# A change to a kernel

A Trainium2 kernel in Tile. Each change is traced through the code before it is run; then its result is given, and at the end why.

## The inputs

From the reference program:

~~~python
D_MODEL = 1024
BATCH = 1
SEQ = 1024
DEPTH = 1
N_META = 16
CHUNK = 128
META_PAD = (-N_META) % CHUNK
RET_HEADS = 8
RET_DK = 64
RET_DV = 128
RET_QK_W = RET_HEADS * RET_DK
RET_V_W = RET_HEADS * RET_DV
MLA_HEADS = 8
MLA_Q_RANK = 384
MLA_KV_RANK = 256
MLA_NOPE = 64
MLA_ROPE = 32
MLA_DV = 64
MLA_QK = MLA_NOPE + MLA_ROPE
D_FF = ((-(-8 * D_MODEL // 3) + 255) // 256) * 256
ROPE_BASE = 10000.0
RMS_EPS = 1e-6
GN_EPS = 1e-5
SPLIT_SIZES = (RET_QK_W, RET_QK_W, RET_V_W, RET_V_W, MLA_Q_RANK, MLA_KV_RANK, MLA_ROPE, D_MODEL, D_MODEL)
SPLIT_IDX = tuple(int(s) for s in np.cumsum(SPLIT_SIZES)[:-1])
D_IN = int(sum(SPLIT_SIZES))
kernel_name = "hybrid_retention_mla_gated_encoder"
_drawn_inputs = setup_inputs
def setup_inputs(seed: int = 0) -> dict:
    key = jax.random.key(seed)
    ks = jax.random.split(key, 24)
    f32 = jnp.float32
    def nrm(k, shape, fan_in):
        return jax.random.normal(k, shape, f32) * (fan_in ** -0.5)
    def gain(k, shape):
        return 1.0 + 0.02 * jax.random.normal(k, shape, f32)
    h_idx = jnp.arange(RET_HEADS, dtype=f32)
    gamma = 1.0 - 2.0 ** (-5.0 - h_idx)
    decay_base = jnp.log(-jnp.log(gamma))
    return {
        'x': jax.random.normal(ks[0], (BATCH, SEQ, D_MODEL), f32),
        'meta_tokens': jax.random.normal(ks[1], (N_META, D_MODEL), f32),
        'norm_mix_w': gain(ks[2], (DEPTH, D_MODEL)),
        'w_in': nrm(ks[3], (DEPTH, D_MODEL, D_IN), D_MODEL),
        'ret_decay_fwd': decay_base[None] + 0.05 * jax.random.normal(ks[4], (DEPTH, RET_HEADS), f32),
        'ret_decay_bwd': decay_base[None] + 0.05 * jax.random.normal(ks[5], (DEPTH, RET_HEADS), f32),
        'ret_gn_w': gain(ks[6], (DEPTH, RET_V_W)),
        'w_ret_out': nrm(ks[7], (DEPTH, RET_V_W, D_MODEL), RET_V_W),
        'mla_q_norm_w': gain(ks[8], (DEPTH, MLA_Q_RANK)),
        'w_uq': nrm(ks[9], (DEPTH, MLA_Q_RANK, MLA_HEADS * MLA_QK), MLA_Q_RANK),
        'mla_kv_norm_w': gain(ks[10], (DEPTH, MLA_KV_RANK)),
        'w_uk': nrm(ks[11], (DEPTH, MLA_KV_RANK, MLA_HEADS * MLA_NOPE), MLA_KV_RANK),
        'w_uv': nrm(ks[12], (DEPTH, MLA_KV_RANK, MLA_HEADS * MLA_DV), MLA_KV_RANK),
        'w_mla_out': nrm(ks[13], (DEPTH, MLA_HEADS * MLA_DV, D_MODEL), MLA_HEADS * MLA_DV),
        'w_o': nrm(ks[14], (DEPTH, D_MODEL, D_MODEL), D_MODEL),
        'norm_ffn_w': gain(ks[15], (DEPTH, D_MODEL)),
        'w_ffn_gate': nrm(ks[16], (DEPTH, D_MODEL, D_FF), D_MODEL),
        'w_ffn_up': nrm(ks[17], (DEPTH, D_MODEL, D_FF), D_MODEL),
        'w_ffn_down': nrm(ks[18], (DEPTH, D_FF, D_MODEL), D_FF),
        'norm_final_w': gain(ks[19], (D_MODEL,)),
    }
def setup_inputs(seed=0):
    import zlib
    import numpy as np
    out = dict(_drawn_inputs(seed))
    spreads = {}
    factors = {'norm_mix_w': 3.718,
     'ret_gn_w': 7.971,
     'mla_q_norm_w': 8.0,
     'mla_kv_norm_w': 8.0,
     'norm_ffn_w': 12.805,
     'norm_final_w': 8.057}
    for name, (base, spread) in spreads.items():
        noise = np.random.default_rng([zlib.crc32(name.encode()), seed]).standard_normal(out[name].shape)
        drawn = base * np.exp(spread * noise) if base else spread * noise
        out[name] = __import__('jax').numpy.asarray(drawn.astype(out[name].dtype))
    for name, factor in factors.items():
        out[name] = (out[name] * factor).astype(out[name].dtype)
    return out
~~~

## The kernel

This version passes the check below.

~~~python
from contextlib import ExitStack
import numpy as np
import concourse.bass as bass
import concourse.tile as tile
from concourse import mybir
from concourse.masks import make_identity
F32 = mybir.dt.float32
F32R = mybir.dt.float32r
AF = mybir.ActivationFunctionType
ALU = mybir.AluOpType
AX = mybir.AxisListType
PSUM = bass.MemoryType.PSUM
DRAM = bass.MemoryType.DRAM
P = 128
D = 1024
S = 1024
NM = 16
L = S + NM
H = 8
DFF = 2816
NF = DFF // P
KT = D // P
NB = S // P
EPS = 1e-6
GN_EPS = 1e-5
RCH = ((0, 512), (512, 512))
ACH = ((0, 348), (348, 346), (694, 346))
FG = ((0, 6), (6, 6), (12, 5), (17, 5))
C_MIX, C_FFN, C_FIN, C_GN, C_QN, C_KVN = 0, 8, 16, 24, 32, 35
NCOL = 37
def build(nc, tc, A, out, stop=None, dbg=None):
    top = ExitStack()
    pe, act, dve, pool = nc.tensor, nc.scalar, nc.vector, nc.gpsimd
    count = [0]
    def mk(pl, shape, tag, dt=F32):
        count[0] += 1
        return pl.tile(list(shape), dt, tag=tag, name=f"{tag}_{count[0]}")
    def sb(ctx, name, bufs=1, side=None, space=None):
        kw = {"reuse_waits": "tile"}
        if side:
            kw["side"] = side
        if space is not None:
            kw["space"] = space
            if space == DRAM:
                kw = {"space": space}
        return ctx.enter_context(tc.tile_pool(name=name, bufs=bufs, **kw))
    load = nc.sync.dma_start
    store = nc.sync.dma_start
    def f(t):
        return t.bitcast(F32)
    cp = sb(top, "const")
    dram = sb(top, "scratch", space=DRAM)
    ident = mk(cp, (P, P), "ident")
    make_identity(nc, ident)
    ones = mk(cp, (P, 1), "ones")
    pool.memset(ones, 1.0)
    eps_c = mk(cp, (P, 1), "eps")
    pool.memset(eps_c, EPS)
    gneps_c = mk(cp, (P, 1), "gneps")
    pool.memset(gneps_c, GN_EPS)
    cols = mk(cp, (P, NCOL), "cols")
    load(cols, A["cols"])
    rstd = mk(cp, (P, NB + 1), "rstd")
    rst2 = mk(cp, (P, NB + 1), "rst2")
    z_d = mk(dram, (H, P, S), "z_d")
    r_d = mk(dram, (KT, P, S), "r_d")
    s_d = mk(dram, (KT, P, S), "s_d")
    o_d = mk(dram, (4, P, S), "o_d")
    l_d = mk(dram, (H, NB, P), "l_d")
    def column(c):
        return cols[:, c : c + 1]
    def weights(pl, src, n, tag="w"):
        raw = mk(pl, (P, n), tag + "r")
        load(raw, src)
        hi = mk(pl, (P, n), tag + "h", F32R)
        lo = mk(pl, (P, n), tag + "l", F32R)
        act.copy(hi, raw)
        dve.tensor_sub(lo, raw, f(hi))
        return hi, lo
    def mm3(ps, sh, sl, mh, ml, start, stop):
        pe.matmul(ps, sh, mh, start=start, stop=False)
        pe.matmul(ps, sh, ml, start=False, stop=False)
        pe.matmul(ps, sl, mh, start=False, stop=stop)
    def gemm(ps, w, xs, kt, lo, n):
        wh, wl = w
        for k in range(kt):
            ks = slice(k * P, (k + 1) * P)
            xh, xl = xs[k]
            mm3(ps, wh[:, ks], wl[:, ks], xh[:, lo : lo + n], xl[:, lo : lo + n], k == 0, k == kt - 1)
    def token_sums(ps, sq, lo, blocks):
        for b in blocks:
            n = P if b < NB else NM
            pe.matmul(ps[:n, b : b + 1], sq[:, b * P - lo : b * P - lo + n], ones, start=True, stop=True)
    def both(fn, blocks):
        fn(P, slice(blocks[0], min(blocks[-1] + 1, NB)))
        if blocks[-1] == NB:
            fn(NM, slice(NB, NB + 1))
    def spread(pspool, tag, dst, col, blocks, lo=0, engine=None):
        for g in range(0, len(blocks), 4):
            bl = blocks[g : g + 4]
            ps = mk(pspool, (P, 512), tag)
            w = 0
            for b in bl:
                n = P if b < NB else NM
                pe.matmul(ps[:, w : w + n], col[:n, b : b + 1].broadcast_to([n, P]), ident[:n, :n], start=True, stop=True)
                w += n
            s0 = bl[0] * P - lo
            act.copy(dst[:, s0 : s0 + w], ps[:, :w])
    right = ExitStack()
    with ExitStack() as c1:
        wp = sb(c1, "w1", 3)
        up = sb(c1, "u")
        rbp = sb(c1, "rb")
        pm = sb(c1, "ps_mm", 4, space=PSUM)
        pc = sb(c1, "ps_core", 1, space=PSUM)
        uh = [mk(up, (P, L), f"uh{k}", F32R) for k in range(KT)]
        ul = [mk(up, (P, L), f"ul{k}", F32R) for k in range(KT)]
        u = list(zip(uh, ul))
        rstd_b = mk(rbp, (P, L), "rstd_b")
        with ExitStack() as c2:
            tb = sb(c2, "tables")
            dec = mk(tb, (P, 2 * H), "dec")
            dmat = [mk(tb, (P, P), f"dmat{h}") for h in range(H)]
            tf = [mk(tb, (P, P), f"tf{p}") for p in range(4)]
            tbk = [mk(tb, (P, P), f"tbk{p}") for p in range(4)]
            kwf = mk(tb, (P, H), "kwf")
            kwb = mk(tb, (P, H), "kwb")
            kwm = mk(tb, (P, H), "kwm")
            gch = mk(tb, (P, H), "gch")
            cosf = mk(tb, (P, L), "cosf")
            sinf = mk(tb, (P, L), "sinf")
            c3 = ExitStack()
            cw = sb(c3, "start", 1)
            cw2 = sb(c3, "start2", 2)
            idx = mk(cw, (P, 4 * P + 3), "idx")
            def rv_weights(p):
                return [weights(wp, A["w_rv"][p, :, i * 1024 : (i + 1) * 1024], 1024) for i in range(2)]
            def rv_block(ps, w, b, ks, n):
                for k in ks:
                    wh, wl = w[k // 4]
                    c = slice((k % 4) * 256, (k % 4) * 256 + 256)
                    t = slice(b * P, b * P + n)
                    mm3(ps[:n, :256], uh[k][:, t], ul[k][:, t], wh[:, c], wl[:, c], k == 0, k == KT - 1)
            def rv_out(v, ps, b, n):
                act.mul(v[:n, b, :], ps[:n, :256], rstd[:n, b : b + 1])
            ssa = mk(cw, (P, L), "ssa")
            ssb = mk(cw, (P, L), "ssb")
            w_rv0 = None
            early = [mk(pm, (P, 512), "mm") for _ in range(4)]
            for k in range(KT):
                xk = mk(cw2, (P, L), "xk")
                load(xk, A["xT"][k])
                if k == 0:
                    w_rv0 = rv_weights(0)
                act.mul(uh[k], xk, column(C_MIX + k))
                dve.scalar_tensor_tensor(ul[k], xk, column(C_MIX + k), f(uh[k]), ALU.mult, ALU.subtract)
                acc = ssa if k % 2 == 0 else ssb
                if k < 2:
                    act.square(acc, xk)
                else:
                    sq = mk(cw2, (P, L), "sq")
                    act.square(sq, xk)
                    pool.tensor_add(acc, acc, sq)
                for b in range(4):
                    rv_block(early[b], w_rv0, b, [k], P)
            pool.tensor_add(ssa, ssa, ssb)
            ps = mk(pc, (P, 512), "tr")
            token_sums(ps, ssa, 0, range(NB + 1))
            def fin(n, bs):
                act.activation(rst2[:n, bs], ps[:n, bs], AF.Sqrt, bias=eps_c[:n], scale=1.0 / D)
                dve.reciprocal(rstd[:n, bs], rst2[:n, bs])
                dve.tensor_mul(rst2[:n, bs], rstd[:n, bs], rstd[:n, bs])
            both(fin, range(NB + 1))
            spread(pc, "u", rstd_b, rstd, list(range(NB + 1)))
            load(idx, A["idx"])
            load(dec, A["dec"].broadcast_to([P, 2 * H]))
            load(cosf, A["cR"])
            load(sinf, A["sR"])
            dve.tensor_mul(cosf, cosf, rstd_b)
            dve.tensor_mul(sinf, sinf, rstd_b)
            act.activation(dec, dec, AF.Exp)
            dve.tensor_scalar(dec, dec, -1.0, None, ALU.mult)
            ip, im = idx[:, 0:P], idx[:, P : 2 * P]
            rowf, rowb = idx[:, 2 * P : 3 * P], idx[:, 3 * P : 4 * P]
            for h in range(H):
                lf, lb = dec[:, h : h + 1], dec[:, H + h : H + h + 1]
                t = mk(cw2, (P, P), "dt")
                dve.tensor_scalar(t, ip, lf, None, ALU.mult)
                dve.scalar_tensor_tensor(t, im, lb, t, ALU.mult, ALU.add)
                act.activation(t, t, AF.Exp)
                dve.tensor_scalar(dmat[h], t, 0.125, None, ALU.mult)
                act.activation(kwf[:, h : h + 1], idx[:, 4 * P : 4 * P + 1], AF.Exp, scale=lf)
                act.activation(kwb[:, h : h + 1], idx[:, 4 * P + 1 : 4 * P + 2], AF.Exp, scale=lb)
                act.activation(kwm[:NM, h : h + 1], idx[:NM, 4 * P + 2 : 4 * P + 3], AF.Exp, scale=lf[:NM])
                hs = slice((h % 2) * 64, (h % 2) * 64 + 64)
                act.activation(tf[h // 2][hs], rowf[hs], AF.Exp, scale=lf[hs])
                act.activation(tbk[h // 2][hs], rowb[hs], AF.Exp, scale=lb[hs])
            act.activation(gch[0:64], dec[0:64, 0:H], AF.Exp, scale=float(P))
            act.activation(gch[64:128], dec[64:128, H : 2 * H], AF.Exp, scale=float(P))
            dve.tensor_scalar(kwf, kwf, 0.125, None, ALU.mult)
            dve.tensor_scalar(kwb, kwb, 0.125, None, ALU.mult)
            dve.tensor_scalar(kwm[:NM], kwm[:NM], 0.125, None, ALU.mult)
            c3.close()
            cw = sb(c2, "core", 1)
            cw2 = sb(c2, "core2", 2)
            def project_v(p):
                v = mk(cw2, (P, NB + 1, 256), "v")
                w = w_rv0 if p == 0 else rv_weights(p)
                for b in range(NB + 1):
                    n = P if b < NB else NM
                    if p == 0 and b < 4:
                        t = early[b]
                    else:
                        t = mk(pm, (P, 512), "mm")
                        rv_block(t, w, b, range(KT), n)
                    rv_out(v, t, b, n)
                return v
            def project_rope(m, dst, chunks):
                w = weights(wp, A["w_in"][m], D)
                for lo, n in chunks:
                    ps = mk(pm, (P, 512), "mm")
                    gemm(ps[:, :n], w, u, KT, lo, n)
                    sw = mk(cw2, (P, 512), "sw")
                    for a, b in ((0, 32), (32, 0), (64, 96), (96, 64)):
                        act.copy(sw[a : a + 32, :n], ps[b : b + 32, :n])
                    c = slice(lo, lo + n)
                    dve.tensor_mul(dst[:, c], ps[:, :n], cosf[:, c])
                    dve.tensor_mul(sw[:, :n], sw[:, :n], sinf[:, c])
                    pool.tensor_add(dst[:, c], dst[:, c], sw[:, :n])
            def project_gate(m, dst):
                w = weights(wp, A["w_in"][m], D)
                for lo, n in RCH:
                    ps = mk(pm, (P, 512), "mm")
                    gemm(ps, w, u, KT, lo, n)
                    t = mk(cw2, (P, 512), "sw")
                    dve.tensor_mul(t, ps, rstd_b[:, lo : lo + n])
                    act.activation(dst[:, lo : lo + n], t, AF.Silu)
            def core(p, v, rq, rk, sil):
                kw = mk(cw, (P, NB, 2, P), "kw")
                km = mk(cw, (P, 2, 64), "km")
                for g in range(2):
                    ps = mk(pc, (P, 4, P), "tr")
                    for c in range(4):
                        pe.transpose(ps[:, c, :], rk[:, (4 * g + c) * P : (4 * g + c + 1) * P], ident)
                    for h in range(2):
                        hh = 2 * p + h
                        src = ps[:, :, h * 64 : h * 64 + 64]
                        act.mul(kw[:, 4 * g : 4 * g + 4, h, 0:64], src, kwf[:, hh : hh + 1])
                        dve.tensor_scalar(kw[:, 4 * g : 4 * g + 4, h, 64:128], src, kwb[:, hh : hh + 1], None, ALU.mult)
                ps = mk(pc, (P, 4, P), "tr")
                pe.transpose(ps[:NM, 0, :], rk[:, S:L], ident)
                for h in range(2):
                    hh = 2 * p + h
                    act.mul(km[:NM, h, :], ps[:NM, 0, h * 64 : h * 64 + 64], kwm[:NM, hh : hh + 1])
                for h in range(2):
                    hh = 2 * p + h
                    hs = slice(h * 64, h * 64 + 64)
                    vs = slice(h * P, (h + 1) * P)
                    qw = mk(cw2, (P, NB, P), "qw")
                    rq3 = rq[hs].rearrange("p (c i) -> p c i", i=P)
                    pool.tensor_mul(qw[0:64], rq3, tf[p][hs].unsqueeze(1).broadcast_to([64, NB, P]))
                    pool.tensor_mul(qw[64:128], rq3, tbk[p][hs].unsqueeze(1).broadcast_to([64, NB, P]))
                    st = mk(cw2, (P, NB, P), "st")
                    um = mk(pc, (P, 4, P), "tr")
                    pe.matmul(um[:64, 0, :], km[:NM, h, :], v[:NM, NB, vs], start=True, stop=True)
                    act.copy(st[0:64, 0, :], um[:64, 0, :])
                    pool.memset(st[64:128, NB - 1, :], 0.0)
                    ups = [mk(pc, (P, 4, P), f"u{'' if g == 0 else 1}") for g in range(2)]
                    for c in range(NB):
                        pe.matmul(ups[c // 4][:, c % 4, :], kw[:, c, h, :], v[:, c, vs], start=True, stop=True)
                    g64f, g64b = gch[0:64, hh : hh + 1], gch[64:128, hh : hh + 1]
                    for c in range(NB - 1):
                        dve.scalar_tensor_tensor(
                            st[0:64, c + 1, :], st[0:64, c, :], g64f, ups[c // 4][0:64, c % 4, :], ALU.mult, ALU.add)
                        b = NB - 1 - c
                        dve.scalar_tensor_tensor(
                            st[64:128, b - 1, :], st[64:128, b, :], g64b, ups[b // 4][64:128, b % 4, :], ALU.mult, ALU.add)
                    for g in range(2):
                        sc = mk(pc, (P, 4, P), "tr")
                        for c in range(4):
                            t = slice((4 * g + c) * P, (4 * g + c + 1) * P)
                            pe.matmul(sc[:, c, :], rk[hs, t], rq[hs, t], start=True, stop=True)
                        a = mk(cw2, (P, 4, P), "a")
                        dve.tensor_mul(a, sc, dmat[hh].unsqueeze(1).broadcast_to([P, 4, P]))
                        y = mk(pc, (P, 4, P), "y")
                        for c in range(4):
                            b = 4 * g + c
                            pe.matmul(y[:, c, :], a[:, c, :], v[:, b, vs], start=True, stop=False)
                            pe.matmul(y[:, c, :], qw[:, b, :], st[:, b, :], start=False, stop=True)
                        bn = mk(cw2, (P, 4, 6), "bn")
                        mv = mk(cw2, (P, 4, 2), "mv")
                        sd = mk(cw2, (P, 4), "sd")
                        for c in range(4):
                            dve.bn_stats(bn[:, c, :], y[:, c, :])
                            dve.bn_aggr(mv[:, c, :], bn[:, c, :])
                        act.activation(sd, mv[:, :, 1], AF.Sqrt, bias=gneps_c)
                        dve.reciprocal(sd, sd)
                        yn = mk(cw2, (P, 4, P), "yn")
                        for c in range(4):
                            dve.tensor_scalar(yn[:, c, :], y[:, c, :], mv[:, c, 0:1], sd[:, c : c + 1], ALU.subtract, ALU.mult)
                        yt = mk(pc, (P, 4, P), "tr")
                        for c in range(4):
                            pe.transpose(yt[:, c, :], yn[:, c, :], ident)
                        zt = mk(cw2, (P, 4 * P), "zt")
                        dve.scalar_tensor_tensor(
                            zt, yt.rearrange("p c i -> p (c i)"), column(C_GN + hh), sil[h][:, g * 512 : g * 512 + 512],
                            ALU.mult, ALU.mult)
                        store(z_d[hh, :, g * 512 : g * 512 + 512], zt)
            for p in range(4):
                v = project_v(p)
                rq = mk(cw2, (P, S), "rq")
                rk = mk(cw2, (P, L), "rk")
                project_rope(p, rq, RCH)
                project_rope(4 + p, rk, ACH)
                sil = []
                for h in range(2):
                    t = mk(cw, (P, S), f"sil{h}")
                    project_gate(8 + 2 * p + h, t)
                    sil.append(t)
                core(p, v, rq, rk, sil)
        with ExitStack() as c2:
            gp = sb(c2, "gates", 2)
            zp = sb(c2, "z")
            z = []
            for k in range(KT):
                raw = mk(gp, (P, S), "zraw")
                load(raw, z_d[k])
                zh = mk(zp, (P, S), f"zh{k}", F32R)
                zl = mk(zp, (P, S), f"zl{k}", F32R)
                act.copy(zh, raw)
                pool.tensor_sub(zl, raw, f(zh))
                z.append((zh, zl))
            def gate(m, lo, n):
                ps = mk(pm, (P, 512), "mm")
                gemm(ps, m, u, KT, lo, n)
                t = mk(gp, (P, 512), "gt")
                dve.tensor_mul(t, ps, rstd_b[:, lo : lo + n])
                g = mk(gp, (P, 512), "g", F32)
                act.activation(g, t, AF.Sigmoid)
                return g
            for m in range(KT):
                w = weights(wp, A["w_in"][24 + m], D)
                for lo, n in RCH:
                    store(s_d[m, :, lo : lo + n], gate(w, lo, n))
            for m in range(KT):
                w = weights(wp, A["w_in"][16 + m], D)
                wo = weights(wp, A["w_ro"][m], D)
                for lo, n in RCH:
                    g = gate(w, lo, n)
                    ps = mk(pm, (P, 512), "mm")
                    gemm(ps, wo, z, KT, lo, n)
                    dve.tensor_mul(g, ps, g)
                    store(r_d[m, :, lo : lo + n], g)
        ap = sb(right, "latent", 1, side="right")
        cq = [(mk(ap, (P, S), f"cqh{k}", F32R), mk(ap, (P, S), f"cql{k}", F32R)) for k in range(3)]
        ckv = [(mk(ap, (P, L), f"ckh{k}", F32R), mk(ap, (P, L), f"ckl{k}", F32R)) for k in range(2)]
        krh, krl = mk(ap, (48, L), "krh", F32R), mk(ap, (48, L), "krl", F32R)
        vt = mk(ap, (P, NB + 1, H, P), "vt", F32R)
        sq_c = mk(ap, (P, NB + 1), "sq_c")
        skv_c = mk(ap, (P, NB + 1), "skv_c")
        with ExitStack() as c2:
            lp = sb(c2, "lat", 1)
            def latent(m0, nk, dst, chunks, cw0, width, col, post, blocks):
                ss = mk(lp, (P, width), "ss")
                for k in range(nk):
                    w = weights(wp, A["w_in"][m0 + k], D)
                    for lo, n in chunks:
                        c = slice(lo, lo + n)
                        ps = mk(pm, (P, 512), "mm")
                        gemm(ps[:, :n], w, u, KT, lo, n)
                        hi, low = dst[k]
                        act.mul(hi[:, c], ps[:, :n], column(cw0 + k))
                        dve.scalar_tensor_tensor(low[:, c], ps[:, :n], column(cw0 + k), f(hi)[:, c], ALU.mult, ALU.subtract)
                        if k == 0:
                            act.square(ss[:, c], ps[:, :n])
                        else:
                            t = mk(lp, (P, 512), "lsq")
                            act.square(t[:, :n], ps[:, :n])
                            pool.tensor_add(ss[:, c], ss[:, c], t[:, :n])
                ps = mk(pc, (P, 512), "tr")
                token_sums(ps, ss, 0, blocks)
                def fin(n, bs):
                    dve.scalar_tensor_tensor(col[:n, bs], ps[:n, bs], 1.0 / (nk * P), rst2[:n, bs], ALU.mult, ALU.mult)
                    act.activation(col[:n, bs], col[:n, bs], AF.Sqrt, bias=eps_c[:n])
                    dve.reciprocal(col[:n, bs], col[:n, bs])
                    dve.scalar_tensor_tensor(col[:n, bs], col[:n, bs], post, rstd[:n, bs], ALU.mult, ALU.mult)
                both(fin, blocks)
            latent(35, 2, ckv, ACH, C_KVN, L, skv_c, 1.0, range(NB + 1))
            wkr = weights(wp, A["w_kr"], KT * 48)
            for lo, n in ACH:
                c = slice(lo, lo + n)
                ps = mk(pm, (P, 512), "mm")
                for k in range(KT):
                    ks = slice(k * 48, (k + 1) * 48)
                    mm3(ps[:48, :n], wkr[0][:, ks], wkr[1][:, ks], uh[k][:, c], ul[k][:, c], k == 0, k == KT - 1)
                cm, sm = mk(lp, (NM, 348), "cm"), mk(lp, (NM, 348), "sm")
                load(cm[:, :n], A["cM"][:NM, c])
                load(sm[:, :n], A["sM"][:NM, c])
                kr = mk(lp, (48, 348), "kr")
                pool.memset(kr, 0.0)
                k1, k2 = mk(lp, (NM, 348), "k1"), mk(lp, (NM, 348), "k2")
                dve.tensor_mul(k1[:, :n], ps[0:16, :n], rstd_b[0:16, c])
                dve.tensor_mul(k2[:, :n], ps[32:48, :n], rstd_b[32:48, c])
                ta, tb_ = mk(lp, (NM, 348), "ta"), mk(lp, (NM, 348), "tb")
                dve.tensor_mul(ta[:, :n], k1[:, :n], cm[:, :n])
                dve.tensor_mul(tb_[:, :n], k2[:, :n], sm[:, :n])
                dve.tensor_sub(kr[0:16, :n], ta[:, :n], tb_[:, :n])
                ta, tb_ = mk(lp, (NM, 348), "ta"), mk(lp, (NM, 348), "tb")
                dve.tensor_mul(ta[:, :n], k1[:, :n], sm[:, :n])
                dve.tensor_mul(tb_[:, :n], k2[:, :n], cm[:, :n])
                dve.tensor_add(kr[32:48, :n], ta[:, :n], tb_[:, :n])
                act.copy(krh[:, c], kr[:, :n])
                dve.tensor_sub(krl[:, c], kr[:, :n], f(krh)[:, c])
            latent(32, 3, cq, RCH, C_QN, S, sq_c, 96.0**-0.5, range(NB))
            wuv = weights(wp, A["w_uv"], D)
            for b in range(NB + 1):
                n = P if b < NB else NM
                t = slice(b * P, b * P + n)
                ps = mk(pm, (P, 512), "mm")
                for k in range(2):
                    ks = slice(k * 512, (k + 1) * 512)
                    mm3(ps[:n], ckv[k][0][:, t], ckv[k][1][:, t], wuv[0][:, ks], wuv[1][:, ks], k == 0, k == 1)
                ps3 = ps[:n].rearrange("p (h d) -> p h d", d=64)
                act.mul(vt[:n, b, :, 0:64], ps3, skv_c[:n, b : b + 1])
                dve.scalar_tensor_tensor(
                    vt[:n, b, :, 64:128], ps3, skv_c[:n, b : b + 1], f(vt)[:n, b, :, 0:64], ALU.mult, ALU.subtract)
    with ExitStack() as c1:
        qk = sb(c1, "qk", 2)
        wa = sb(c1, "wa", 2)
        ps_s = sb(c1, "ps_s", 4, space=PSUM)
        ps_t = sb(c1, "ps_t", 2, space=PSUM)
        ps_o = sb(c1, "ps_o", 1, space=PSUM)
        ps_m = sb(c1, "ps_m", 1, space=PSUM)
        qr_d = [[mk(dram, (P, S), f"qr{i}{j}") for j in range(2)] for i in range(2)]
        with ExitStack() as c2:
            rp = sb(c2, "rope", 1)
            rp2 = sb(c2, "rope2", 2)
            wx = [weights(wa, A["w_uq"][4 + i], 384, "q") for i in range(2)]
            for lo, n in RCH:
                c = slice(lo, lo + n)
                cm, sm = mk(rp, (P, 512), "qcm"), mk(rp, (P, 512), "qsm")
                load(cm, A["cM"][:, c])
                load(sm, A["sM"][:, c])
                xx = []
                for i in range(2):
                    ps = mk(ps_m, (P, 512), "m")
                    gemm(ps, wx[i], cq, 3, lo, n)
                    t = mk(rp, (P, 512), f"x{i}")
                    act.copy(t, ps)
                    xx.append(t)
                for i in range(2):
                    ta, tb_ = mk(rp, (P, 512), "ra"), mk(rp, (P, 512), "rb_")
                    dve.tensor_mul(ta, xx[i], cm)
                    pool.tensor_mul(tb_, xx[1 - i], sm)
                    (dve.tensor_add if i else dve.tensor_sub)(ta, ta, tb_)
                    hi, lw = mk(rp2, (P, 512), "rh", F32R), mk(rp2, (P, 512), "rl", F32R)
                    act.copy(hi, ta)
                    dve.tensor_sub(lw, ta, f(hi))
                    store(qr_d[i][0][:, c], f(hi))
                    store(qr_d[i][1][:, c], f(lw))
        w1 = sb(c1, "att1", 1)
        w2 = sb(c1, "att2", 2)
        ptp = sb(c1, "pt", 2)
        skv_b = mk(w1, (P, L), "skv_b")
        spread(ps_t, "t", skv_b, skv_c, list(range(NB + 1)))
        def heads(p):
            wq = weights(wa, A["w_uq"][p], 384, "q")
            wk = weights(wa, A["w_uk"][p], 256, "k")
            qs, ks = [], []
            for h in range(2):
                hh = 2 * p + h
                q = [mk(qk, (96, S), f"q{j}", F32R) for j in range(2)]
                k = [mk(qk, (96, L), f"k{j}", F32R) for j in range(2)]
                for j, kj in enumerate((krh, krl)):
                    load(f(k[j])[64:80], f(kj)[0:16])
                    load(f(k[j])[80:96], f(kj)[32:48])
                    for i in range(2):
                        load(f(q[j])[64 + 16 * i : 80 + 16 * i], qr_d[i][j][hh * 16 : hh * 16 + 16])
                qs.append(q)
                ks.append(k)
            for lo, n in ACH:
                c = slice(lo, lo + n)
                ps = mk(ps_m, (P, 512), "m")
                gemm(ps[:, :n], wk, ckv, 2, lo, n)
                for h in range(2):
                    hs = slice(64 * h, 64 * h + 64)
                    kf = mk(w2, (64, 348), "kf")
                    dve.tensor_mul(kf[:, :n], ps[hs, :n], skv_b[hs, c])
                    act.copy(ks[h][0][0:64, c], kf[:, :n])
                    pool.tensor_sub(ks[h][1][0:64, c], kf[:, :n], f(ks[h][0])[0:64, c])
            for lo, n in RCH:
                c = slice(lo, lo + n)
                ps = mk(ps_m, (P, 512), "m")
                gemm(ps, wq, cq, 3, lo, n)
                for h in range(2):
                    hs = slice(64 * h, 64 * h + 64)
                    act.copy(qs[h][0][0:64, c], ps[hs])
                    dve.tensor_sub(qs[h][1][0:64, c], ps[hs], f(qs[h][0])[0:64, c])
            return qs, ks
        def attend(hh, q, k):
            ou = mk(w2, (64, S), "ou")
            sums = mk(w2, (P, NB, 3), "sums")
            for qc in range(4):
                pth = mk(ptp, (P, NB + 1, 256), "pth", F32R)
                ptl = mk(ptp, (P, NB + 1, 256), "ptl", F32R)
                tm = None
                prs = []
                for s in range(2):
                    qb = 2 * qc + s
                    t = slice(qb * P, (qb + 1) * P)
                    mx = mk(w2, (P, 3), "mx")
                    nm = mk(w2, (P, 2), "nm")
                    pr = mk(w2, (P, L), "pr")
                    sps = []
                    for j, (lo, n) in enumerate(ACH):
                        ps = mk(ps_s, (P, 512), "s")
                        c = slice(lo, lo + n)
                        mm3(ps[:, :n], q[0][:, t], q[1][:, t], k[0][:, c], k[1][:, c], True, True)
                        dve.reduce_max(mx[:, j : j + 1], ps[:, :n], axis=AX.X)
                        sps.append(ps)
                    dve.tensor_reduce(nm[:, 0:1], mx, axis=AX.X, op=ALU.max, negate=True)
                    dve.tensor_mul(nm[:, 1:2], nm[:, 0:1], sq_c[:, qb : qb + 1])
                    for j, (lo, n) in enumerate(ACH):
                        act.activation(pr[:, lo : lo + n], sps[j][:, :n], AF.Exp, bias=nm[:, 1:2],
                                       scale=sq_c[:, qb : qb + 1], accum_out=sums[:, qb, j : j + 1])
                    prs.append(pr)
                    for g in range(2):
                        tp = mk(ps_t, (P, 4, P), "t")
                        for i in range(4):
                            b = 4 * g + i
                            pe.transpose(tp[:, i, :], pr[:, b * P : (b + 1) * P], ident)
                        d = (slice(None), slice(4 * g, 4 * g + 4), slice(s * P, (s + 1) * P))
                        act.copy(pth[d], tp)
                        dve.tensor_sub(ptl[d], tp, f(pth)[d])
                tm = mk(ps_t, (P, 4, P), "t")
                for s in range(2):
                    pe.transpose(tm[:NM, s, :], prs[s][:, S:L], ident)
                tmf = tm[:NM, 0:2, :].rearrange("p s i -> p (s i)")
                act.copy(pth[:NM, NB, :], tmf)
                dve.tensor_sub(ptl[:NM, NB, :], tmf, f(pth)[:NM, NB, :])
                po = mk(ps_o, (P, 512), "o")
                for b in range(NB + 1):
                    n = P if b < NB else NM
                    for x, j in ((pth, 0), (ptl, 1)):
                        pe.matmul(po[:, :256], vt[:n, b, hh, :], x[:n, b, :], start=(b == 0 and j == 0), stop=(b == NB and j == 1))
                tmp = mk(w2, (64, 256), "ot")
                act.copy(tmp, po[64:128, :256])
                dve.tensor_add(ou[:, qc * 256 : qc * 256 + 256], po[0:64, :256], tmp)
            sm = mk(w2, (P, NB), "sm")
            dve.tensor_reduce(sm, sums, axis=AX.X, op=ALU.add)
            dve.reciprocal(sm, sm)
            tp = mk(ps_t, (P, 4, P), "t")
            pe.transpose(tp[:NB, 0, :], sm, ident)
            rr = mk(w2, (NB, P), "rr")
            act.copy(rr, tp[:NB, 0, :])
            store(l_d[hh], rr)
            lb = mk(w1, (64, S), "lb")
            load(lb, l_d[hh].rearrange("b i -> (b i)").unsqueeze(0).broadcast_to([64, S]))
            pool.tensor_mul(ou, ou, lb)
            store(o_d[hh // 2, (hh % 2) * 64 : (hh % 2) * 64 + 64, :], ou)
        for p in range(4):
            qs, ks = heads(p)
            for h in range(2):
                attend(2 * p + h, qs[h], ks[h])
    right.close()
    with ExitStack() as c1:
        wp = sb(c1, "w3", 3)
        hp = sb(c1, "h2")
        h2 = [[mk(hp, (P, 512), f"h2{m}{c}") for c in range(2)] for m in range(KT)]
        pm = sb(c1, "ps_mm3", 6, space=PSUM)
        pr_ = sb(c1, "ps_r3", 2, space=PSUM)
        r2c = mk(hp, (P, NB + 1), "r2c")
        rs2_b = mk(hp, (P, S), "rs2_b")
        slot = sb(c1, "slot", 56)
        t3 = sb(c1, "t3", 2)
        ssum = [mk(hp, (P, 512), f"ssum{c}") for c in range(2)]
        def slots():
            return mk(slot, (P, 512), "slot", F32R), mk(slot, (P, 512), "slot", F32R)
        def gemm_s(ps, w, xs, kt, c):
            wh, wl = w
            for k in range(kt):
                ks = slice(k * P, (k + 1) * P)
                xh, xl = xs[k][c]
                mm3(ps, wh[:, ks], wl[:, ks], xh, xl, k == 0, k == kt - 1)
        o = []
        for k in range(4):
            oc = []
            for c in range(2):
                raw = mk(t3, (P, 512), "ta3")
                load(raw, o_d[k, :, c * 512 : c * 512 + 512])
                oh, ol = slots()
                act.copy(oh, raw)
                dve.tensor_sub(ol, raw, f(oh))
                oc.append((oh, ol))
            o.append(oc)
        mg = []
        for m in range(KT):
            w = weights(wp, A["w_mo"][m], 512)
            mc = []
            for c in range(2):
                cs = slice(c * 512, c * 512 + 512)
                sg, r = mk(t3, (P, 512), "tb3"), mk(t3, (P, 512), "tc3")
                load(sg, s_d[m, :, cs])
                load(r, r_d[m, :, cs])
                ps = mk(pm, (P, 512), "mm")
                gemm_s(ps, w, o, 4, c)
                dve.tensor_mul(sg, ps, sg)
                pool.tensor_add(r, r, sg)
                gh, gl = slots()
                act.copy(gh, r)
                dve.tensor_sub(gl, r, f(gh))
                mc.append((gh, gl))
            mg.append(mc)
        def norm_cols(ss_c, c, dst):
            ps = mk(pr_, (P, 512), "r3")
            bl = range(4 * c, 4 * c + 4)
            token_sums(ps, ss_c, c * 512, bl)
            bs = slice(4 * c, 4 * c + 4)
            act.activation(r2c[:, bs], ps[:, bs], AF.Sqrt, bias=eps_c, scale=1.0 / D)
            dve.reciprocal(r2c[:, bs], r2c[:, bs])
            spread(pr_, "r3", dst, r2c, list(bl))
        u2 = [[None, None] for _ in range(KT)]
        for c in range(2):
            for m in range(KT):
                w = weights(wp, A["w_o"][m], D)
                xk = mk(t3, (P, 512), "ta3")
                load(xk, A["xT"][m, :, c * 512 : c * 512 + 512])
                ps = mk(pm, (P, 512), "mm")
                gemm_s(ps, w, mg, KT, c)
                dve.tensor_add(h2[m][c], ps, xk)
                hi, lw = slots()
                act.mul(hi, h2[m][c], column(C_FFN + m))
                dve.scalar_tensor_tensor(lw, h2[m][c], column(C_FFN + m), f(hi), ALU.mult, ALU.subtract)
                u2[m][c] = (hi, lw)
                if m == 0:
                    act.square(ssum[c], h2[m][c])
                else:
                    t = mk(t3, (P, 512), "tc3")
                    act.square(t, h2[m][c])
                    pool.tensor_add(ssum[c], ssum[c], t)
            norm_cols(ssum[c], c, rs2_b)
        for gi, (g0, gn) in enumerate(FG):
            hid = []
            for j in range(g0, g0 + gn):
                wg = weights(wp, A["w_g"][j], D)
                wu = weights(wp, A["w_u"][j], D)
                hc = []
                for c in range(2):
                    cs = slice(c * 512, c * 512 + 512)
                    pg = mk(pm, (P, 512), "mm")
                    gemm_s(pg, wg, u2, KT, c)
                    pu = mk(pm, (P, 512), "mm")
                    gemm_s(pu, wu, u2, KT, c)
                    tg, tu = mk(t3, (P, 512), "ta3"), mk(t3, (P, 512), "tb3")
                    dve.tensor_mul(tg, pg, rs2_b[:, cs])
                    act.activation(tg, tg, AF.Silu)
                    dve.tensor_mul(tu, pu, rs2_b[:, cs])
                    pool.tensor_mul(tu, tu, tg)
                    hh, hl = slots()
                    act.copy(hh, tu)
                    dve.tensor_sub(hl, tu, f(hh))
                    hc.append((hh, hl))
                hid.append(hc)
            last = gi == len(FG) - 1
            order = [(m, c) for c in range(2) for m in range(KT)] if last else [(m, c) for m in range(KT) for c in range(2)]
            w, wm = None, None
            for m, c in order:
                if w is None or wm != m:
                    w, wm = weights(wp, A["w_d"][m, :, g0 * P : (g0 + gn) * P], gn * P), m
                ps = mk(pm, (P, 512), "mm")
                gemm_s(ps, w, hid, gn, c)
                dve.tensor_add(h2[m][c], ps, h2[m][c])
                if last:
                    if m == 0:
                        act.square(ssum[c], h2[m][c])
                    else:
                        t = mk(t3, (P, 512), "tc3")
                        act.square(t, h2[m][c])
                        pool.tensor_add(ssum[c], ssum[c], t)
                    if m == KT - 1:
                        norm_cols(ssum[c], c, rs2_b)
                        for i in range(KT):
                            cs = slice(c * 512, c * 512 + 512)
                            dve.scalar_tensor_tensor(h2[i][c], h2[i][c], column(C_FIN + i), rs2_b[:, cs], ALU.mult, ALU.mult)
                            store(out[i, :, cs], h2[i][c])
    top.close()
def _tiles(w):
    k, m = w.shape
    return w.reshape(k // P, P, m // P, P).transpose(2, 1, 0, 3).reshape(m // P, P, k)
def host_arrays(inp):
    g = {n: np.asarray(a) for n, a in inp.items()}
    x = g["x"][0]
    w_in = g["w_in"][0]
    cut = np.cumsum([512, 512, 1024, 1024, 384, 256, 32, 1024, 1024])[:-1]
    rq, rk, rv, rg, wcq, wckv, wkr, wg1, wg2 = np.split(w_in, cut, axis=1)
    a = {}
    a["xT"] = np.concatenate([x, g["meta_tokens"]], axis=0).T.reshape(KT, P, L)
    a["w_in"] = np.concatenate([_tiles(t) for t in (rq, rk, rg, wg1, wg2, wcq, wckv)], axis=0)
    a["w_rv"] = rv.reshape(KT, P, 4, 256).transpose(2, 1, 0, 3).reshape(4, P, KT * 256)
    pad = np.zeros((D, 16), np.float32)
    a["w_kr"] = np.concatenate([wkr[:, :16], pad, wkr[:, 16:]], axis=1).reshape(KT, P, 48).transpose(1, 0, 2).reshape(P, KT * 48)
    a["w_ro"] = _tiles(g["w_ret_out"][0])
    a["w_mo"] = _tiles(g["w_mla_out"][0])
    a["w_o"] = _tiles(g["w_o"][0])
    uq = g["w_uq"][0].reshape(384, H, 96)
    a["w_uq"] = _tiles(np.concatenate(
        [uq[:, :, :64].reshape(384, 512), uq[:, :, 64:80].reshape(384, P), uq[:, :, 80:].reshape(384, P)], axis=1))
    a["w_uk"] = _tiles(g["w_uk"][0])
    a["w_uv"] = g["w_uv"][0].reshape(2, P, 512).transpose(1, 0, 2).reshape(P, 1024)
    a["w_g"] = _tiles(g["w_ffn_gate"][0])
    a["w_u"] = _tiles(g["w_ffn_up"][0])
    a["w_d"] = _tiles(g["w_ffn_down"][0])
    vec = [g[n].reshape(-1) for n in ("norm_mix_w", "norm_ffn_w", "norm_final_w", "ret_gn_w", "mla_q_norm_w", "mla_kv_norm_w")]
    a["cols"] = np.concatenate(vec).reshape(NCOL, P).T
    a["dec"] = np.concatenate([g["ret_decay_fwd"].reshape(-1), g["ret_decay_bwd"].reshape(-1)]).reshape(1, 2 * H)
    pos = np.concatenate([np.arange(NM, L), np.arange(NM)]).astype(np.float32)
    def rot(half):
        inv = np.float32(10000.0) ** (-np.arange(half, dtype=np.float32) / np.float32(half))
        ang = inv.astype(np.float32)[:, None] * pos[None, :]
        return np.cos(ang).astype(np.float32), np.sin(ang).astype(np.float32)
    c, s = rot(32)
    a["cR"] = np.concatenate([c, c, c, c], axis=0)
    a["sR"] = np.concatenate([-s, s, -s, s], axis=0)
    c, s = rot(16)
    a["cM"] = np.tile(c, (H, 1))
    a["sM"] = np.tile(s, (H, 1))
    i = np.arange(P, dtype=np.float32)
    rel = i[None, :] - i[:, None]
    one = np.ones((P, 1), np.float32)
    a["idx"] = np.concatenate(
        [np.maximum(rel, 0), np.maximum(-rel, 0), one * (i + 1)[None], one * (P - i)[None],
         (P - 1 - i)[:, None], i[:, None], (NM - 1 - i)[:, None]], axis=1).astype(np.float32)
    return {n: np.ascontiguousarray(t, dtype=np.float32) for n, t in a.items()}
def kernel(**inputs):
    import concourse.bacc as bacc
    from concourse.bass_utils import run_bass_kernel_spmd
    arrays = host_arrays(inputs)
    nc = bacc.Bacc("TRN2", target_bir_lowering=False, num_devices=1)
    aps = {n: nc.dram_tensor("in_" + n, a.shape, mybir.dt.from_np(a.dtype), kind="ExternalInput").ap() for n, a in arrays.items()}
    out = nc.dram_tensor("out_y", (KT, P, S), F32, kind="ExternalOutput").ap()
    with tile.TileContext(nc) as tc:
        build(nc, tc, aps, out)
    r = run_bass_kernel_spmd(nc, [{"in_" + n: a for n, a in arrays.items()}], core_ids=[0])
    y = np.asarray(r.results[0]["out_y"])
    return np.ascontiguousarray(y.reshape(D, S).T).reshape(1, S, D)
~~~

## The check

Each version is built for the chip and then run in the instruction-level simulator with its race detector on. The run must end, and the outputs must be finite and agree with the reference within bounds. A version can fail by a data race, a semaphore race, a deadlock, NaN or inf, wrong values, a read of memory that it has not written, or a refusal by the build. The simulator fills memory that was never written with NaN and refuses most reads of bytes that still belong to an earlier tile. Tile gives a tile its slot at its first write; tiles of one tag take their slots in the order in which the code first writes them, while other ready work may be reordered; a deadlock over slots is found when the kernel is built.

## Change 1, to the kernel above

~~~diff
--- before.py
+++ after.py
@@ -133,8 +133,8 @@
             cw = sb(c3, "start", 1)
             cw2 = sb(c3, "start2", 2)
             idx = mk(cw, (P, 4 * P + 3), "idx")
-            def rv_weights(p):
-                return [weights(wp, A["w_rv"][p, :, i * 1024 : (i + 1) * 1024], 1024) for i in range(2)]
+            def rv_weights(p, i):
+                return weights(wp, A["w_rv"][p, :, i * 1024 : (i + 1) * 1024], 1024)
             def rv_block(ps, w, b, ks, n):
                 for k in ks:
                     wh, wl = w[k // 4]
@@ -143,35 +143,37 @@
                     mm3(ps[:n, :256], uh[k][:, t], ul[k][:, t], wh[:, c], wl[:, c], k == 0, k == KT - 1)
             def rv_out(v, ps, b, n):
                 act.mul(v[:n, b, :], ps[:n, :256], rstd[:n, b : b + 1])
-            ssa = mk(cw, (P, L), "ssa")
-            ssb = mk(cw, (P, L), "ssb")
-            w_rv0 = None
-            early = [mk(pm, (P, 512), "mm") for _ in range(4)]
+            w_rv0 = []
+            early = [mk(pc, (P, 2, 256), t) for t in ("tr", "u", "u1", "y")]
+            ps = mk(pm, (P, 512), "mm")
             for k in range(KT):
                 xk = mk(cw2, (P, L), "xk")
                 load(xk, A["xT"][k])
-                if k == 0:
-                    w_rv0 = rv_weights(0)
+                if k % 4 == 0:
+                    w_rv0.append(rv_weights(0, k // 4))
                 act.mul(uh[k], xk, column(C_MIX + k))
                 dve.scalar_tensor_tensor(ul[k], xk, column(C_MIX + k), f(uh[k]), ALU.mult, ALU.subtract)
-                acc = ssa if k % 2 == 0 else ssb
-                if k < 2:
-                    act.square(acc, xk)
-                else:
-                    sq = mk(cw2, (P, L), "sq")
-                    act.square(sq, xk)
-                    pool.tensor_add(acc, acc, sq)
-                for b in range(4):
-                    rv_block(early[b], w_rv0, b, [k], P)
-            pool.tensor_add(ssa, ssa, ssb)
-            ps = mk(pc, (P, 512), "tr")
-            token_sums(ps, ssa, 0, range(NB + 1))
+                sq = mk(cw2, (P, L), "sq")
+                act.square(sq, xk)
+                wh, wl = w_rv0[k // 4]
+                c = slice((k % 4) * 256, (k % 4) * 256 + 256)
+                for b in range(NB):
+                    t = slice(b * P, b * P + P)
+                    e = early[b // 2][:, b % 2, :]
+                    s = k == 0 and b % 2 == 0
+                    pe.matmul(e, uh[k][:, t], wh[:, c], start=s, stop=False, skip_group_check=True)
+                    pe.matmul(e, uh[k][:, t], wl[:, c], start=False, stop=False, skip_group_check=True)
+                    pe.matmul(e, ul[k][:, t], wh[:, c], start=False, stop=k == KT - 1, skip_group_check=True)
+                for b in range(NB + 1):
+                    n = P if b < NB else NM
+                    pe.matmul(ps[:n, b : b + 1], sq[:, b * P : b * P + n], ones, start=k == 0 and b == 0,
+                              stop=k == KT - 1, skip_group_check=True)
             def fin(n, bs):
                 act.activation(rst2[:n, bs], ps[:n, bs], AF.Sqrt, bias=eps_c[:n], scale=1.0 / D)
                 dve.reciprocal(rstd[:n, bs], rst2[:n, bs])
                 dve.tensor_mul(rst2[:n, bs], rstd[:n, bs], rstd[:n, bs])
             both(fin, range(NB + 1))
-            spread(pc, "u", rstd_b, rstd, list(range(NB + 1)))
+            spread(pm, "mm", rstd_b, rstd, list(range(NB + 1)))
             load(idx, A["idx"])
             load(dec, A["dec"].broadcast_to([P, 2 * H]))
             load(cosf, A["cR"])
@@ -205,11 +207,11 @@
             cw2 = sb(c2, "core2", 2)
             def project_v(p):
                 v = mk(cw2, (P, NB + 1, 256), "v")
-                w = w_rv0 if p == 0 else rv_weights(p)
+                w = w_rv0 if p == 0 else [rv_weights(p, i) for i in range(2)]
                 for b in range(NB + 1):
                     n = P if b < NB else NM
-                    if p == 0 and b < 4:
-                        t = early[b]
+                    if p == 0 and b < NB:
+                        t = early[b // 2][:, b % 2, :]
                     else:
                         t = mk(pm, (P, 512), "mm")
                         rv_block(t, w, b, range(KT), n)
@@ -352,9 +354,10 @@
                     dve.tensor_mul(g, ps, g)
                     store(r_d[m, :, lo : lo + n], g)
         ap = sb(right, "latent", 1, side="right")
+        wa = sb(right, "wa", 1, side="right")
         cq = [(mk(ap, (P, S), f"cqh{k}", F32R), mk(ap, (P, S), f"cql{k}", F32R)) for k in range(3)]
         ckv = [(mk(ap, (P, L), f"ckh{k}", F32R), mk(ap, (P, L), f"ckl{k}", F32R)) for k in range(2)]
-        krh, krl = mk(ap, (48, L), "krh", F32R), mk(ap, (48, L), "krl", F32R)
+        kr_d = [mk(dram, (48, L), f"kr{j}") for j in range(2)]
         vt = mk(ap, (P, NB + 1, H, P), "vt", F32R)
         sq_c = mk(ap, (P, NB + 1), "sq_c")
         skv_c = mk(ap, (P, NB + 1), "skv_c")
@@ -409,8 +412,11 @@
                 dve.tensor_mul(ta[:, :n], k1[:, :n], sm[:, :n])
                 dve.tensor_mul(tb_[:, :n], k2[:, :n], cm[:, :n])
                 dve.tensor_add(kr[32:48, :n], ta[:, :n], tb_[:, :n])
-                act.copy(krh[:, c], kr[:, :n])
-                dve.tensor_sub(krl[:, c], kr[:, :n], f(krh)[:, c])
+                krh = mk(lp, (48, 348), "krh", F32R)
+                act.copy(krh, kr)
+                dve.tensor_sub(kr, kr, f(krh))
+                store(kr_d[0][:, c], f(krh)[:, :n])
+                store(kr_d[1][:, c], kr[:, :n])
             latent(32, 3, cq, RCH, C_QN, S, sq_c, 96.0**-0.5, range(NB))
             wuv = weights(wp, A["w_uv"], D)
             for b in range(NB + 1):
@@ -425,9 +431,8 @@
                 dve.scalar_tensor_tensor(
                     vt[:n, b, :, 64:128], ps3, skv_c[:n, b : b + 1], f(vt)[:n, b, :, 0:64], ALU.mult, ALU.subtract)
     with ExitStack() as c1:
-        qk = sb(c1, "qk", 2)
-        wa = sb(c1, "wa", 2)
-        ps_s = sb(c1, "ps_s", 4, space=PSUM)
+        qk = sb(c1, "qk", 3)
+        ps_s = sb(c1, "ps_s", 2, space=PSUM)
         ps_t = sb(c1, "ps_t", 2, space=PSUM)
         ps_o = sb(c1, "ps_o", 1, space=PSUM)
         ps_m = sb(c1, "ps_m", 1, space=PSUM)
@@ -435,7 +440,7 @@
         with ExitStack() as c2:
             rp = sb(c2, "rope", 1)
             rp2 = sb(c2, "rope2", 2)
-            wx = [weights(wa, A["w_uq"][4 + i], 384, "q") for i in range(2)]
+            wx = [weights(rp2, A["w_uq"][4 + i], 384, "wx") for i in range(2)]
             for lo, n in RCH:
                 c = slice(lo, lo + n)
                 cm, sm = mk(rp, (P, 512), "qcm"), mk(rp, (P, 512), "qsm")
@@ -460,6 +465,7 @@
                     store(qr_d[i][1][:, c], f(lw))
         w1 = sb(c1, "att1", 1)
         w2 = sb(c1, "att2", 2)
+        w3 = sb(c1, "att3", 3)
         ptp = sb(c1, "pt", 2)
         skv_b = mk(w1, (P, L), "skv_b")
         spread(ps_t, "t", skv_b, skv_c, list(range(NB + 1)))
@@ -471,9 +477,9 @@
                 hh = 2 * p + h
                 q = [mk(qk, (96, S), f"q{j}", F32R) for j in range(2)]
                 k = [mk(qk, (96, L), f"k{j}", F32R) for j in range(2)]
-                for j, kj in enumerate((krh, krl)):
-                    load(f(k[j])[64:80], f(kj)[0:16])
-                    load(f(k[j])[80:96], f(kj)[32:48])
+                for j in range(2):
+                    load(f(k[j])[64:80], kr_d[j][0:16])
+                    load(f(k[j])[80:96], kr_d[j][32:48])
                     for i in range(2):
                         load(f(q[j])[64 + 16 * i : 80 + 16 * i], qr_d[i][j][hh * 16 : hh * 16 + 16])
                 qs.append(q)
@@ -499,7 +505,7 @@
             return qs, ks
         def attend(hh, q, k):
             ou = mk(w2, (64, S), "ou")
-            sums = mk(w2, (P, NB, 3), "sums")
+            sums = mk(w2, (P, NB), "sums")
             for qc in range(4):
                 pth = mk(ptp, (P, NB + 1, 256), "pth", F32R)
                 ptl = mk(ptp, (P, NB + 1, 256), "ptl", F32R)
@@ -508,21 +514,18 @@
                 for s in range(2):
                     qb = 2 * qc + s
                     t = slice(qb * P, (qb + 1) * P)
-                    mx = mk(w2, (P, 3), "mx")
-                    nm = mk(w2, (P, 2), "nm")
-                    pr = mk(w2, (P, L), "pr")
-                    sps = []
-                    for j, (lo, n) in enumerate(ACH):
-                        ps = mk(ps_s, (P, 512), "s")
-                        c = slice(lo, lo + n)
-                        mm3(ps[:, :n], q[0][:, t], q[1][:, t], k[0][:, c], k[1][:, c], True, True)
-                        dve.reduce_max(mx[:, j : j + 1], ps[:, :n], axis=AX.X)
-                        sps.append(ps)
-                    dve.tensor_reduce(nm[:, 0:1], mx, axis=AX.X, op=ALU.max, negate=True)
-                    dve.tensor_mul(nm[:, 1:2], nm[:, 0:1], sq_c[:, qb : qb + 1])
-                    for j, (lo, n) in enumerate(ACH):
-                        act.activation(pr[:, lo : lo + n], sps[j][:, :n], AF.Exp, bias=nm[:, 1:2],
-                                       scale=sq_c[:, qb : qb + 1], accum_out=sums[:, qb, j : j + 1])
+                    mx = mk(w3, (P, 2), "mx")
+                    nm = mk(w3, (P, 1), "nm")
+                    pr = mk(w3, (P, L), "pr")
+                    for j in range(2):
+                        ps = mk(ps_s, (P, 2, 512), "s")
+                        for i in range(2):
+                            c = slice(j * 520 + i * 260, j * 520 + i * 260 + 260)
+                            mm3(ps[:, i, :260], q[0][:, t], q[1][:, t], k[0][:, c], k[1][:, c], True, True)
+                        dve.tensor_scalar(pr[:, j * 520 : j * 520 + 520].rearrange("p (i n) -> p i n", n=260), ps[:, :, :260],
+                                          sq_c[:, qb : qb + 1], None, ALU.mult, ALU.max, accum_out=mx[:, j : j + 1])
+                    dve.tensor_reduce(nm, mx, axis=AX.X, op=ALU.max, negate=True)
+                    act.activation(pr, pr, AF.Exp, bias=nm, accum_out=sums[:, qb : qb + 1])
                     prs.append(pr)
                     for g in range(2):
                         tp = mk(ps_t, (P, 4, P), "t")
@@ -547,8 +550,7 @@
                 act.copy(tmp, po[64:128, :256])
                 dve.tensor_add(ou[:, qc * 256 : qc * 256 + 256], po[0:64, :256], tmp)
             sm = mk(w2, (P, NB), "sm")
-            dve.tensor_reduce(sm, sums, axis=AX.X, op=ALU.add)
-            dve.reciprocal(sm, sm)
+            dve.reciprocal(sm, sums)
             tp = mk(ps_t, (P, 4, P), "t")
             pe.transpose(tp[:NB, 0, :], sm, ident)
             rr = mk(w2, (NB, P), "rr")
@@ -558,10 +560,13 @@
             load(lb, l_d[hh].rearrange("b i -> (b i)").unsqueeze(0).broadcast_to([64, S]))
             pool.tensor_mul(ou, ou, lb)
             store(o_d[hh // 2, (hh % 2) * 64 : (hh % 2) * 64 + 64, :], ou)
+        qs, ks = heads(0)
         for p in range(4):
-            qs, ks = heads(p)
-            for h in range(2):
-                attend(2 * p + h, qs[h], ks[h])
+            attend(2 * p, qs[0], ks[0])
+            nxt = heads(p + 1) if p < 3 else None
+            attend(2 * p + 1, qs[1], ks[1])
+            if nxt:
+                qs, ks = nxt
     right.close()
     with ExitStack() as c1:
         wp = sb(c1, "w3", 3)
~~~

### Trace

**Step 1. The hunks in order.**
- `rv_weights(p, i)` now returns one pair of weights. Pool `w1`, tags wr, wh, wl.
- The start loop: `early` becomes four `(P, 2, 256)` tiles in `pc` (tags tr, u, u1, y). `ps` moves to `pm`. `ssa` and `ssb` go, and token sums accumulate in PSUM over k. `spread` uses `pm`.
- `project_v`: blocks 0 to 7 come from `early`.
- `wa` becomes a right-side pool with one buffer. `krh` and `krl` leave `latent` for the DRAM tiles `kr_d`.
- The kr loop: a `krh` tile in `lp`, an in-place subtraction, two stores.
- Attention pools: `qk` 3, `ps_s` 2 and `att3` 3. `wx` is in `rope2`.
- `heads` loads from `kr_d`.
- `attend`: two score tiles of two banks each, a DVE scale with a max accumulator, one Exp; `sums` is (P, NB).
- The driver calls `heads(p + 1)` between the two `attend` calls.

**Step 2. Are the accumulation groups that share a bank sound?** Each early tile is 2·256·4 = 2048 B, one bank; `pm` 4 + `pc` 4 = 8 banks. At k=0, b=0, `s` is true: the bank's bits are cleared on all four quadrants and columns 0-255 are overwritten. The next two matmuls add. At k=0, b=1, `s` is false: columns 256-511 still have clear bits, so the first write overwrites and the next two add. At k=4 the weights are `w_rv0[1]`, appended in that trip, with `c` = 0:256. At k=7, b=7 the last matmul stops the group. The Trainium skill's PSUM page gives this as a valid idiom: `first_mm` only on the first matmul of the bank, with disjoint columns.

Could b=1 be scheduled before b=0's clearing matmul? Both first matmuls need `uh[0]` and `wh`, and both write the one bank of the tile `early[0]`, where Tile keeps two TensorE instructions in queue order, the earlier one first. Matmuls then execute in issue order. No schedule is visible that inverts them.

**Step 3. The token sums.** `start=k == 0 and b == 0` writes 128 partitions and so clears all quadrants. Columns 1-7 overwrite, and so does column 8 on partitions 0-15. For k=1..7 every column adds. In column 8, partitions 16-31 get set bits over stale data, but `both` calls `fin(NM, slice(8, 9))`, which reads only 16 rows. `sq` has two slots, each released after its nine matmuls. `ps` is not rebound before `fin` reads it, and it is never shared with another start.

**Step 4. Slots around the start.** Live in `pm`: `ps`, then three tiles from `spread` (groups of 4, 4 and 1), four in all; `project_v`'s block 8 reuses one. The early tiles hold all of `pc` until `rv_out`, and nothing between asks for `pc`. The first `core` asks for "tr" after its readers in program order. `rv_block` for block 8 gets `w[k // 4]` from a list of two pairs; `project_v(1)` builds the same form. Two of the three weight slots are held meanwhile, and `weights` takes the third. No cycle results.

**Step 5. The kr bytes.** `memset` fills all 48×348. For the last chunk, n=346, `act.copy(krh, kr)` reads columns 346-347, which are zero and written. `dve.tensor_sub(kr, kr, f(krh))` is elementwise in place. The stores cover columns 0-347, 348-693 and 694-1039, so `kr_d` is complete on 48 rows. `heads` reads rows 0:16 and 32:48 through tracked DRAM tiles. The low part is now stored as F32, unrounded by a write. It is the small remainder left by the high part, so what a float32r read can drop is negligible. The tile that the matmul reads is filled by a DMA through an `f(...)` view, as its rows 64-95 were earlier, so the producer kind is unchanged.

**Step 6. Space in the latent phase, in bytes, small tiles rounded to 32.** Const 512+96+160+128 = 896; `w1` 9·4096 = 36864; `u` 16·4160 = 66560; `rb` 4160; together 108480. Right: cq 24576, ckv 16640, vt 36864, two small 128 = 78208; `wa` 3·1536+3·1024 = 7680. `lat`: ss 4160, lsq 2048, eight tiles of 1408 = 11264, sum 17472. Total 211840 against about 212,800, leaving about 1,000. It fits, though tightly.

**Step 7. Space in attention.** Const and right 86784; `qk` 3·16512 = 49536; `att1` 8256; `att2` 2·7104 = 14208; `att3` 3·4224 = 12672; `pt` 36864. Sum 208320, under by about 4,500. The rope phase is smaller. PSUM: 2·2 + 2 + 1 + 1 = 8 banks.

**Step 8. The scores.** j=0 covers columns 0-259 and 260-519; j=1 covers 520-779 and 780-1039. Each `mm3` starts and stops in its own bank at `ps[:, i, :260]`. The DVE reads (P, 2, 260) from PSUM, one tensor input, and writes the matching view of `pr`. The scalar is an fp32 [P, 1] column. With `None` as second scalar, is `ALU.max` the accumulator's operation? The call has that form with `accum_out`; the Trainium skill does not say how op1 is used there. Under that reading `mx[:, j]` is the scaled maximum over both free dims. If the accumulator began at zero, the result would still be an upper bound, harmless for rows whose maximum is positive. `nm` is minus the maximum, and `act.activation(pr, pr, AF.Exp, bias=nm, ...)` gives exp(s·x − max), matching the old formula with the scale moved ahead. `sums[:, qb]` receives all 1040 terms, so the old three-way reduction is not needed. The eight columns are all written before `reciprocal`.

**Step 9. Slots in attention.** `heads(0)` takes two of three slots per q/k tag. `heads(1)` takes the third for h=0, and for h=1 the slot of head 0, whose readers all precede in `attend(0)`. `attend(1)` uses `qs[1]`, still held. `heads(2)` needs the slots of heads 1 and 2, both finished by then. At p=3 `nxt` is None, and both last heads are already built. `pr` with three slots: two live until `tm`, and the next qc takes the third, then the first. `wa` with one slot waits only on earlier gemms. `wx` needs two slots and has two. Every wait points backwards in program order.

**Step 10. Weighing.** No fault was found. The riskiest new access is the odd block's first write without start; it is closed by `s = k == 0 and b % 2 == 0` with issue order on the tensor engine. What remains open is the builder's handling of `accum_out` with max over a 3-D operand, and about 1,000 bytes of room in the latent phase. The forecast is a pass.

Verdict before the run: it passes the check (chance of passing: 82 in 100).

### Result

The version passed the check.

## Why change 1 passed

A near version deadlocked:

~~~text
DeadlockException: Deadlock detected!
Tile qr_833_6048 (needed by I-6049, InstDMACopy from kernel.py::74) is waiting for a slot of tag 'qr' of pool 'wa' (bufs=1); all of that tag's slots are held by qr_798_5912.
Tile kr_1132_7499 (needed by I-7500, InstDMACopy from kernel.py::74) is waiting for a slot of tag 'kr' of pool 'wa' (bufs=1); all of that tag's slots are held by kr_943_6572.
Tile qh_799_5914 (needed by I-5916, InstTensorCopy from kernel.py::77) is waiting for a slot of tag 'qh' of pool 'wa' (bufs=1); all of that tag's slots are held by qh_796_5908.
[cut]
~~~

From that version to this one:

~~~diff
--- before.py
+++ after.py
@@ -441,5 +441,5 @@
             rp = sb(c2, "rope", 1)
             rp2 = sb(c2, "rope2", 2)
-            wx = [weights(wa, A["w_uq"][4 + i], 384, "q") for i in range(2)]
+            wx = [weights(rp2, A["w_uq"][4 + i], 384, "wx") for i in range(2)]
             for lo, n in RCH:
                 c = slice(lo, lo + n)
~~~

The easiest break was the rope phase, where two weight sets live together: `for i in range(2)` uses `wx[0]` and `wx[1]` in each of the two `RCH` chunks. The change cuts `wa` to one buffer, so that list must live elsewhere. `wx = [weights(rp2, ..., 384, "wx") ...]` puts it in `rope2`, which has two.

The near version kept `weights(wa, ..., 384, "q")`. Its message says qh_799 waits while qh_796 holds the only slot. The code gives the cycle: `wx[0]` is freed only after its second-chunk `gemm`. That product writes the third "m" tile of `ps_m`, which has one buffer. The second "m" tile goes to `wx[1]` in the first chunk, and tiles of one tag are first written in code order, so it must come first. It needs qh_799. The raw tile qr_798 cannot be released either, because `act.copy(hi, raw)` has no destination, so qr_833 waits on it. The kr_1132 wait is likely downstream.

The rule, from the stated slot behaviour and the message, is that a tag needs as many slots as it has tiles live together. Later `wa` tags hold one live tile each, since `heads` finishes with `wq` and `wk` before the next call. In the passing kernel, `wa = sb(c1, "wa", 2)` protected the same list.

The trace in hindsight. The forecast was right. Step 9 decided it: "`wx` needs two slots and has two", though it traced no cycle for one slot. One clause there is false: "`wa` with one slot waits only on earlier gemms"; a raw tile of tag qr or kr waits on `act.copy(hi, raw)` and `dve.tensor_sub(lo, raw, f(hi))`. The sums 211840 and 208320 recount correctly. Step 2 rested on the queue order that Tile keeps within one bank of a tile, and step 8 left open how `accum_out` uses `ALU.max`; the pass bears out the order in step 2 for this build in the simulator. For step 8 it shows only that the form builds and gives a usable shift: `nm` enters both `pr` and `sums`, so it cancels in the softmax, and correct values do not prove that `mx` holds the exact maximum. The room of about 1,000 bytes in the latent phase also sufficed. Chip behaviour: not run.

To carry over. When a pool's buffer count is cut, look at every list built from one of its tags, and count the tiles still to be read when the next is first written, including reads held back by a one-buffer PSUM tag.
